# A change to a kernel

A Trainium2 kernel in raw Bass. Each change is traced through the code before it is run; then its result is given, and at the end why.

## The inputs

From the reference program:

~~~python
D_MODEL = 1024
BATCH = 1
SEQ = 1024
DEPTH = 1
DEC_BATCH = 1
DEC_SEQ = 32
PAST_LEN = 1024
CHUNK = 64
N_META = 16
HEAD_DIM = 64
FOX_HEADS = 8
SB_HEADS = 8
FOX_WIDTH = FOX_HEADS * HEAD_DIM
SB_WIDTH = SB_HEADS * HEAD_DIM
Q_BLOCK = 128
NORM_EPS = 1e-6
MASK_VALUE = -1e30
PEER_HEADS = 8
PEER_N_KEYS = 128
PEER_N_EXPERTS = PEER_N_KEYS * PEER_N_KEYS
PEER_DK = 256
PEER_HALF = PEER_DK // 2
PEER_TOPK = 16
PEER_BLOCK = 256
IN_SIZES = (FOX_WIDTH, FOX_WIDTH, FOX_WIDTH, FOX_HEADS, SB_WIDTH, SB_WIDTH, SB_WIDTH, D_MODEL, D_MODEL)
IN_WIDTH = sum(IN_SIZES)
SPLIT_POINTS = tuple(int(s) for s in np.cumsum(IN_SIZES)[:-1])
kernel_name = "gated_fox_stickbreak_peer_stream_step"
_drawn_inputs = setup_inputs
def setup_inputs(seed: int = 0) -> dict:
    key = jax.random.key(seed)
    ks = jax.random.split(key, 24)
    nrm = lambda k, shape, s=1.0: jax.random.normal(k, shape, jnp.float32) * s
    cache_len = N_META + PAST_LEN
    return {
        "x_prompt": nrm(ks[0], (BATCH, SEQ, D_MODEL)),
        "x_sample": nrm(ks[1], (DEC_BATCH, DEC_SEQ, D_MODEL)),
        "cache_fox_k": nrm(ks[2], (DEPTH, DEC_BATCH, cache_len, FOX_HEADS, HEAD_DIM)),
        "cache_fox_v": nrm(ks[3], (DEPTH, DEC_BATCH, cache_len, FOX_HEADS, HEAD_DIM)),
        "cache_fox_logf": jax.nn.log_sigmoid(2.0 + nrm(ks[4], (DEPTH, DEC_BATCH, cache_len, FOX_HEADS), 0.5)),
        "cache_sb_k": nrm(ks[5], (DEPTH, DEC_BATCH, cache_len, SB_HEADS, HEAD_DIM)),
        "cache_sb_v": nrm(ks[6], (DEPTH, DEC_BATCH, cache_len, SB_HEADS, HEAD_DIM)),
        "meta_tokens": nrm(ks[7], (N_META, D_MODEL)),
        "norm_mix": 1.0 + nrm(ks[8], (DEPTH, D_MODEL), 0.02),
        "w_in": nrm(ks[9], (DEPTH, D_MODEL, IN_WIDTH), D_MODEL ** -0.5),
        "b_forget": 2.0 + nrm(ks[10], (DEPTH, FOX_HEADS), 0.1),
        "fox_q_norm": 1.0 + nrm(ks[11], (DEPTH, HEAD_DIM), 0.02),
        "fox_k_norm": 1.0 + nrm(ks[12], (DEPTH, HEAD_DIM), 0.02),
        "w_o_fox": nrm(ks[13], (DEPTH, FOX_WIDTH, D_MODEL), FOX_WIDTH ** -0.5),
        "w_o_sb": nrm(ks[14], (DEPTH, SB_WIDTH, D_MODEL), SB_WIDTH ** -0.5),
        "w_out": nrm(ks[15], (DEPTH, D_MODEL, D_MODEL), D_MODEL ** -0.5),
        "norm_ffn": 1.0 + nrm(ks[16], (DEPTH, D_MODEL), 0.02),
        "w_peer_q": nrm(ks[17], (DEPTH, D_MODEL, PEER_HEADS * PEER_DK), D_MODEL ** -0.5),
        "peer_sub_keys_1": nrm(ks[18], (DEPTH, PEER_N_KEYS, PEER_HALF), PEER_HALF ** -0.5),
        "peer_sub_keys_2": nrm(ks[19], (DEPTH, PEER_N_KEYS, PEER_HALF), PEER_HALF ** -0.5),
        "expert_u": nrm(ks[20], (DEPTH, PEER_N_EXPERTS, D_MODEL), D_MODEL ** -0.5),
        "expert_v": nrm(ks[21], (DEPTH, PEER_N_EXPERTS, D_MODEL), PEER_HEADS ** -0.5),
    }
def setup_inputs(seed=0):
    import zlib
    import numpy as np
    out = dict(_drawn_inputs(seed))
    spreads = {}
    factors = {'cache_fox_logf': 74.27,
     'norm_mix': 2.693,
     'fox_q_norm': 5.33,
     'fox_k_norm': 3.129,
     'norm_ffn': 4.852}
    for name, (base, spread) in spreads.items():
        noise = np.random.default_rng([zlib.crc32(name.encode()), seed]).standard_normal(out[name].shape)
        drawn = base * np.exp(spread * noise) if base else spread * noise
        out[name] = __import__('jax').numpy.asarray(drawn.astype(out[name].dtype))
    for name, factor in factors.items():
        out[name] = (out[name] * factor).astype(out[name].dtype)
    return out
~~~

## The kernel

This version passes the check below. Parts that the changes do not touch are left out, as marked.

~~~python
from contextlib import ExitStack
import concourse.bass as bass
from concourse import mybir
F32 = mybir.dt.float32
F32R = mybir.dt.float32r
BF16 = mybir.dt.bfloat16
U32 = mybir.dt.uint32
ALU = mybir.AluOpType
ACT = mybir.ActivationFunctionType
AX = mybir.AxisListType
P = 128
D = 1024
KD = D // P
HEADS = 8
DH = 64
WID = HEADS * DH
META = 16
NP = META + 1024
NS = 32
PAST = META + 1024
KS = PAST + NS
# ... lines 22 to 27 stand in the diff
BANK = 512
START = 1
NK = 128
TOPK = 16
PAIRS = HEADS // 2
PW = 2 * DH
LOT = 4
# ... lines 35 to 56 stand in the diff
    for which, r0, n, at in parts:
        eng.dma_start(dests[which][at:at + n, :], src[r0:r0 + n, :]).then_inc(sem, 16)
    return 16 * len(parts)
class Chain:
    def __init__(self, eng, sem, base=0):
        self.eng, self.sem, self.base, self.n = eng, sem, base, 0
    def __call__(self, ins):
        self.n += 1
        ins.then_inc(self.sem, 1)
        self.eng.wait_ge(self.sem, self.base + self.n)
QK = (0, 1, 3, 4)
# ... lines 68 to 77 stand in the diff
        self.staged, self.normed, self.turned = {}, {}, {}
        self.s_stored, self.t_stored = {}, {}
        self.all_staged, self.all_turned, self.all_normed, self.all_s, self.all_t = [], [], [], [], []
        staged = normed = turned = 0
        slots, banks = [0] * 4, [0] * NT
        for g, tiles in enumerate(NEW):
# ... lines 84 to 102 left out
            self.all_turned.append(turned)
            self.all_normed.append(normed)
            self.all_s.append(list(slots))
            self.all_t.append(list(banks))
# ... lines 107 to 116 stand in the diff
    return [blocks[i:i + 4] for i in range(0, len(blocks), 4)]
class Plan:
    def __init__(self):
        self.units, self.pairs, self.cks = [], [], []
        self.first, self.end, self.first_pair = [], [], []
        for g, subs in enumerate(WAVES):
# ... lines 123 to 147 left out
        self.turns, at = [], 0
        for u in self.units:
            groups = turn_groups(u[5])
            self.turns.append([(at + i, b) for i, b in enumerate(groups)])
            at += len(groups)
        last = lambda xs, i: max(n for n, u in enumerate(self.units) if u[xs] == i)
        self.pair_last = [last(1, i) for i in range(len(self.pairs))]
# ... lines 155 to 169 stand in the diff
                done += w
# ... lines 171 to 179 stand in the diff
        return j % LOT == 0 or (j % LOT == 1 and j // LOT % 2 == 1)
def merge_steps(tiles):
    steps = [("outputs",), ("y", 0), ("y", 1), ("merged",), ("h", 0), ("h", 1), ("norm",), ("turned",)]
    picks = [(hp, ti) for hp in range(PAIRS) for ti in range(len(tiles))]
    for h in range(HEADS):
        ready = [x for x in picks[:1] if x[0] < h // 2]
        steps.append(("queries", h, ready[0] if ready else None))
        picks = picks[len(ready):]
    steps += [("halves", x) for x in picks]
# ... lines 189 to 198 stand in the diff
    cq = keep["cq"]
    ident, ident_b, masks, iota16 = consts["ident"], consts["ident_b"], consts["masks"], consts["iota16"]
    slots = ALL_SLOTS
    dve_slots = [sum(plan.on_dve(i) for i in range(k)) for k in range(slots + 1)]
    pe_slots = [k - n for k, n in enumerate(dve_slots)]
    with ExitStack() as ctx:
        sb = lambda n, s, d=F32: ctx.enter_context(nc.sbuf_tensor(n, s, d))
        sem = lambda n: ctx.enter_context(nc.semaphore(n))
        uv = [sb(f"uv{i}", [P, 2, D]) for i in range(NU)]
        nr = [sb(f"nr{i}", [P, D]) for i in range(3)]
        held = [sb(f"held{i}", [P, D]) for i in range(2)]
        diag = [sb(f"diag{i}", [P, P]) for i in range(ND)]
        rows_u = sb("rows_u", [P, 4, NK], U32)
        gw = sb("gw", [P, 4, NK])
# ... lines 213 to 217 left out
        rows_pk = sb("rows_pk", [P, NK // 4], U32)
        gw_pk = sb("gw_pk", [P, NK // 4])
        sel = sb("sel", [P, NS])
# ... lines 221 to 229 left out
        at = [0]
# ... lines 231 to 241 left out
        at[0] = ARENA - KINDS * (KS + 10 * PW + 2 * P)
# ... lines 243 to 245 left out
        at[0] = 0
        kt = [[kt0[k], carve(KS)] for k in range(KINDS)]
        vt = [[vt0[k], carve(10, PW)] for k in range(KINDS)]
# ... lines 249 to 253 left out
        at[0] = 0
        wring = [carve(CW) for _ in range(NW)]
        gates_at = at[0]
        gate = [carve(KINDS, D) for _ in range(2)]
# ... lines 258 to 260 left out
        xh = [carve(D) for _ in range(2)]
# ... lines 262 to 264 left out
        rest = [carve(4, NK) for _ in range(2)]
# ... lines 266 to 273 left out
        xt, xr = ot, xh
        at[0] = gates_at
# ... lines 276 to 282 left out
        at[0] = merged_at
        lt = carve(1 + META + 2 * P)[0:HEADS]
        ct = carve(1 + META + 2 * P)[0:HEADS]
        at[0] = project_end
# ... lines 287 to 289 left out
        ls, cs = carve(KS)[0:HEADS], carve(KS)[0:HEADS]
# ... lines 291 to 294 left out
        pv = ctx.enter_context(nc.psum_tensor("pv", [P, D], F32))
        pb = ctx.enter_context(nc.psum_tensor("pb", [P, 6, BANK], F32))
# ... lines 297 to 300 left out
        xt_in, xg_ready = sem("xt_in"), sem("xg_ready")
        xr_in = [sem(f"xr_in{i}") for i in range(2)]
# ... lines 303 to 319 left out
        turned, turned_out = sem("turned_b"), sem("turned_b_out")
        summed_up, o_out = sem("summed_up"), sem("o_out")
        gates_in = [sem(f"gates_in{i}") for i in range(2)]
        x_in = [sem(f"x_in_m{i}") for i in range(2)]
# ... lines 324 to 327 left out
        y_ready, merged = sem("y_ready"), sem("merged")
# ... lines 329 to 332 left out
        h_stored = sem("h_stored")
# ... lines 334 to 339 left out
        uv_in = [sem(f"uv_in{i}") for i in range(NU)]
        dotted, gelu, weighted = sem("dotted"), sem("gelu"), sem("weighted")
# ... lines 342 to 359 stand in the diff
            return PAIRS * plan.tiles[g][0]
        def tiles_to(g):
            return sum(len(x) for x in NEW[:g])
        def chunk_no(g, c):
            return g * (2 * COLS + CHUNKS) + c
        def wait_chunk_used(eng, n):
            g, c = divmod(n, 2 * COLS + CHUNKS)
            used = g * (COLS + 4)
            if c < 2 * COLS:
                if c % 2:
                    eng.wait_ge(proj_ready, proj.staged[g, c // 2, len(NEW[g]) - 1])
# ... lines 371 to 374 left out
            first, nt = plan.tiles[g][0], len(plan.tiles[g])
# ... lines 376 to 379 left out
            elif c < 4:
                eng.wait_ge(y_ready, 2 * first + (c // 2 + 1) * nt)
            else:
                eng.wait_ge(h_ready, 2 * first + (c // 2 - 1) * nt)
        with nc.Block() as block:
            @block.sync
            def _(sp):
                def load_pair(i):
                    g, sub, hp = plan.pairs[i]
# ... lines 389 to 405 stand in the diff
                            here(kt[k][b][:, 0:PAST], key_past[rows, :])
                            here(kt[k][b][:, PAST:KS], key[rows, NP:T])
                            here(vt[k][b][:, 0:8, :], v_past[META:PAST, rows].rearrange("(j p) n -> p j n", p=P))
                            here(vt[k][b][0:META, 8, :], v_past[0:META, rows])
                            here(vt[k][b][0:NS, 9, :], v_s[:, rows])
                def load_ck(i):
                    g, sub, h = plan.cks[i]
# ... lines 413 to 419 stand in the diff
                    wait_chunk_used(sp, n - NW)
                    sp.dma_start(wring[n % NW], io["w_stream"][c]).then_inc(chunk_in[n % NW], 16)
                def load_half(g, c):
                    n = chunk_no(g, c)
                    if n >= NW:
                        wait_chunk_used(sp, n - NW)
# ... lines 426 to 450 stand in the diff
                        sp.dma_start(dram["c_s"], cs).then_inc(c_stored, 16)
                def project(g):
                    if not g:
                        sp.dma_start(g_mix[:], io["norm_mix"]).then_inc(small_in, 16)
                        sp.dma_start(gam[:, 0, :], io["fox_q_norm"].partition_broadcast(P)).then_inc(small_in, 16)
                        sp.dma_start(gam[:, 1, :], io["fox_k_norm"].partition_broadcast(P)).then_inc(small_in, 16)
                        sp.dma_start(bf[:], io["b_forget"].partition_broadcast(P)).then_inc(small_in, 16)
                        sp.dma_start(wff[:], io["w_ff"].rearrange("(k p) n -> p k n", p=P)).then_inc(small_in, 16)
                        sp.dma_start(ls[:, 0:PAST], io["cache_logf_t"]).then_inc(small_in, 16)
# ... lines 460 to 465 stand in the diff
                    for c in range(COLS):
                        for n in (2 * c + NW, 2 * c + 1 + NW):
# ... lines 468 to 485 left out
                for g, tiles in enumerate(plan.tiles):
# ... lines 487 to 493 left out
                    sp.wait_ge(o_out, plan.end[g])
                    for c in range(NW):
# ... lines 496 to 523 stand in the diff
                    if k >= NU:
                        if plan.on_dve(k - NU):
                            pool.wait_ge(summed, dve_slots[k - NU + 1])
                        else:
                            pool.wait_ge(valued, pe_slots[k - NU + 1])
                    pool.indirect_dma_start(out=uv[k % NU][:].rearrange("p a n -> p (a n)"), out_offset=None,
                                            in_=io["expert_uv"][:, :],
                                            in_offset=bass.IndirectOffsetOnAxis(ap=slot_index(k), axis=0)
                                            ).then_inc(uv_in[k % NU], 16)
# ... lines 533 to 560 stand in the diff
            def _(pe):
                def scores(n):
# ... lines 563 to 567 left out
                    for m, c0, c1 in plan.pieces[n]:
                        if m >= 3:
                            kind, count = plan.taken[m - 3]
                            pe.wait_ge(piece_taken[kind], count)
                        masked = c1 > diag_at
                        mm = nc.tensor.matmul(pb[0:r, m % 3, 0:c1 - c0], qt[k][pair % 2][half, tj * P:tj * P + r],
                                              kt[k][pair % 2][half, c0:c1], start=True, stop=not masked)
                        if masked:
                            m0 = max(diag_at, c0)
                            mm = nc.tensor.matmul(pb[0:r, m % 3, m0 - c0:c1 - c0], ident_b[:, 0:r],
                                                  masks[:, k, m0 - diag_at:c1 - diag_at], start=False, stop=True)
                        mm.then_inc(scored, 1)
                def turn(n, group):
# ... lines 581 to 587 left out
                    for j, (slot, c0, w) in enumerate(blocks):
                        mm = nc.tensor.transpose(pb[0:w, 3 + i % 2, j * P:j * P + r], prob[k][plan.kind_no[n] % 2][0:r, c0:c0 + w],
                                                 ident[0:r, 0:r])
                    mm.then_inc(turned, 1)
                def values(n):
# ... lines 593 to 598 left out
                    for j, (slot, c0, w) in enumerate(blocks):
                        mm = nc.tensor.matmul(po[0:r], probt[n % 2][0:w, slot, 0:r],
                                              vt[k][pair % 2][0:w, slot, hh * DH:(hh + 1) * DH],
                                              start=j == 0, stop=j == len(blocks) - 1)
# ... lines 603 to 613 stand in the diff
                        pe.wait_ge(diag_made, n + 1)
                        for c in range(2):
                            mm = nc.tensor.matmul(pv[:, c * BANK:(c + 1) * BANK], diag[n % ND][:],
                                                  uv[k % NU][:, 1, c * BANK:(c + 1) * BANK], start=n == first, stop=n == last)
                        mm.then_inc(valued, 1)
                def fold():
# ... lines 620 to 626 stand in the diff
                        if b:
                            background(b - 1)
                def attend(g):
                    n0, units = plan.first[g], plan.end[g] - plan.first[g]
# ... lines 631 to 640 left out
                def merge(g):
# ... lines 642 to 750 left out
                def project(g):
# ... lines 752 to 758 left out
                    def column_half(c, half):
# ... lines 760 to 762 left out
                        for ti, t in enumerate(tiles):
# ... lines 764 to 769 left out
                            if half:
                                mm.then_inc(proj_ready, 1)
                        if half == 0:
                            mm.then_inc(chunk_used, 1)
                    def turn_column(c, ti):
# ... lines 775 to 781 left out
                        for f in range(4):
                            mm = nc.tensor.transpose(pt[:, f * P:f * P + r], stage[proj.slot(c, ti)][0:r, f * P:(f + 1) * P], ident[0:r, 0:r])
                        mm.then_inc(col_turned, 1)
                    def turn_logs():
                        pe.wait_ge(logf_ready, g + 1)
                        for ti, t in enumerate(tiles):
                            r = rows_of(t)
                            mm = nc.tensor.transpose(pf[0:HEADS, ti * P:ti * P + r], logf[0:r, ti, :], ident[0:r, 0:r])
                        mm.then_inc(lt_ready, 1)
                    def turn_sums():
# ... lines 792 to 798 stand in the diff
                        pe.wait_ge(s_used, banks_before(g))
                        pe.wait_ge(q_out, wave_heads(g))
# ... lines 801 to 814 left out
                for g in range(len(WAVES)):
# ... lines 816 to 820 left out
                    attend(g)
                    merge(g)
# ... lines 823 to 829 stand in the diff
                def magnitudes(n):
# ... lines 831 to 834 left out
                    if i >= 2:
                        before = plan.unit_of[1, i - 2]
                        act.wait_ge(turned, plan.turns[before][-1][0] + 1)
                        act.wait_ge(exponent, i - 1)
                    z, mag = prob[1][i % 2], low[i % 2]
                    for m, c0, c1 in plan.pieces[n]:
                        act.wait_ge(scored, m + 1)
                        nc.scalar.activation(z[0:r, c0:c1], pb[0:r, m % 3, 0:c1 - c0], ACT.Copy)
                        nc.scalar.activation(mag[0:r, c0:c1], pb[0:r, m % 3, 0:c1 - c0], ACT.Abs).then_inc(piece_taken[1], 1)
# ... lines 844 to 978 left out
                def project(g):
# ... lines 980 to 988 left out
                    def store_column(c):
                        for ti, t in enumerate(tiles):
                            r, sem = rows_of(t), s_stored[proj.slot(c, ti)]
                            row = stage[proj.slot(c, ti)]
                            if c == 1:
                                act.wait_ge(normed, proj.normed[g, c, ti])
                                store_rows(act, (io["fk_p"], io["fk_s"]), row, t, sem)
                            elif c in (2, 4, 5):
                                act.wait_ge(staged, proj.staged[g, c, ti])
                                store_rows(act, {2: (io["fv_p"], io["fv_s"]), 4: (io["sk_p"], io["sk_s"]), 5: (io["sv_p"], io["sv_s"])}[c],
# ... lines 999 to 1005 stand in the diff
                            act.wait_ge(col_turned_out, n + 1)
                            for r0, w, at in positions(t):
                                act.dma_start(dram[SCRATCH[c]][:, at:at + w].rearrange("(g p) t -> p g t", p=P),
                                              tst[n % NT].rearrange("p (g t) -> p g t", g=4)[:, :, r0:r0 + w]).then_inc(t_stored[n % NT], 16)
                    def take_column(c, ti):
                        r, slot = rows_of(tiles[ti]), proj.slot(c, ti)
                        act.wait_ge(proj_ready, proj.staged[g, c, ti])
                        if c >= 2:
                            if c - 2 in QK:
                                act.wait_ge(col_turned, proj.turned[g, c - 2, ti] + 1)
# ... lines 1016 to 1080 left out
            def _(dve):
# ... lines 1082 to 1116 left out
                def dot(b):
                    row = normed_row(tile_of(b * LOT))
                    for k in range(b * LOT, (b + 1) * LOT):
                        dve.wait_ge(uv_in[k % NU], 16 * (k // NU + 1))
                        u = uv[k % NU][:, 0, :]
                        nc.vector.tensor_tensor_reduce(out=u, in0=u, in1=row[:], scale=1.0, scalar=0.0, op0=ALU.mult, op1=ALU.add,
                                                       accum_out=dots[b % 2][:, k % LOT:k % LOT + 1]).then_inc(dotted, 1)
                def weigh(b):
# ... lines 1125 to 1127 left out
                    if b >= 2:
                        dve.wait_ge(diag_made, pe_slots[(b - 1) * LOT])
# ... lines 1130 to 1136 stand in the diff
                            continue
# ... lines 1138 to 1163 stand in the diff
                        weigh(b)
                def attend(g):
                    n0, units = plan.first[g], plan.end[g] - plan.first[g]
# ... lines 1167 to 1174 left out
                def top16(values, scores, left, index):
                    rows = range(len(values))
                    first = [mark(nc.vector.max(values[i][:, 0:8], scores[i])) for i in rows]
                    taken = []
                    for i in rows:
                        dve.wait_ge(picked, first[i])
# ... lines 1181 to 1201 left out
                def pick_experts(t, ti, part):
# ... lines 1203 to 1224 left out
                    else:
# ... lines 1226 to 1233 left out
                        dve.wait_ge(picked, last)
                        last = mark(nc.vector.reciprocal(sm[0:r, 1], sm[0:r, 0]))
                        dve.wait_ge(picked, last)
                        last = mark(nc.vector.tensor_tensor(gw[0:r, t % 4].rearrange("p (h k) -> p h k", h=HEADS), ex[0:r],
                                                            sm[0:r, 1].unsqueeze(2).to_broadcast([r, HEADS, TOPK]), ALU.mult))
                        dve.wait_ge(picked, last)
                        dve.sem_inc(named, 1)
                def numbers(r, i):
                    grid = [r, HEADS, TOPK, TOPK]
                    last = mark(nc.vector.tensor_tensor(hit[0:r], caf[0:r, i].unsqueeze(3).to_broadcast(grid),
                                                        iota16[0:r].unsqueeze(1).unsqueeze(1).to_broadcast(grid), ALU.is_equal))
                    dve.wait_ge(picked, last)
                    last = mark(nc.vector.tensor_tensor(hit[0:r], hit[0:r], idf[0:r, i].unsqueeze(2).to_broadcast(grid), ALU.mult))
                    dve.wait_ge(picked, last)
                    last = mark(nc.vector.tensor_reduce(picked_e[0:r, i], hit[0:r], AX.X, ALU.add))
                    dve.wait_ge(picked, last)
                def merge(g):
                    tiles = plan.tiles[g]
                    def merge_rows(c):
# ... lines 1253 to 1259 stand in the diff
                                if k == 0:
                                    ins.then_inc(dve_step, 1)
                                    step.n += 1
                            step(ins)
                            nc.vector.tensor_tensor(gate[ti][0:r, 0, cols], gate[ti][0:r, 0, cols], gate[ti][0:r, 1, cols],
                                                    ALU.add).then_inc(merged, 1)
                    def add_rows(c):
# ... lines 1267 to 1273 stand in the diff
                        dve.wait_ge(g_in, 16 * (g + 1))
                        for ti, t in enumerate(tiles):
                            r = query_rows(t)
                            dve.wait_ge(h_sq, t + 1)
                            nc.vector.tensor_scalar(st[0:r, 1:2], st[0:r, 0:1], 1.0 / D, EPS, ALU.mult, ALU.add).then_inc(h_ms, 1)
# ... lines 1279 to 1281 left out
                            nc.vector.tensor_tensor(nr[t % 3][0:r], nr[t % 3][0:r], g_row[0:r], ALU.mult).then_inc(nr_ready, 1)
                    for s, name in enumerate(merge_steps(tiles)):
# ... lines 1284 to 1291 left out
                        elif name[0] == "halves":
                            pick_halves(g, *name[1])
                        elif name[0] == "experts":
# ... lines 1295 to 1300 stand in the diff
                    def head_norms(c):
                        for ti, t in enumerate(tiles):
                            r = rows_of(t)
                            row = stage[proj.slot(c, ti)][0:r]
# ... lines 1305 to 1307 left out
                            nc.vector.tensor_scalar(hs[0:r, ti, 0, :], hs[0:r, ti, 0, :], 1.0 / DH, EPS, ALU.mult, ALU.add).then_inc(hms, 1)
                        for ti, t in enumerate(tiles):
# ... lines 1310 to 1314 left out
                            nc.vector.tensor_tensor(by_head, by_head, gam[0:r, c, :].unsqueeze(1).to_broadcast([r, HEADS, DH]),
                                                    ALU.mult).then_inc(normed, 1)
# ... lines 1317 to 1378 left out
                for g in range(len(WAVES)):
                    project(g)
                    attend(g)
                    merge(g)
# ... lines 1383 to 1389 stand in the diff
        with nc.Block() as block:
            @block.gpsimd
# ... lines 1392 to 1404 left out
def build(nc, io):
    dram = {
# ... lines 1407 to 1409 left out
    dram = {n: nc.dram_tensor(f"scratch_{n}", list(s), F32, kind="Internal").ap() for n, s in dram.items()}
# ... lines 1411 to 1430 left out
def kernel(**inputs):
    import numpy as np
# ... lines 1433 to 1439 stand in the diff
    blocks = lambda m, w: m.reshape(m.shape[0] // P, P, m.shape[1] // w, w)
    wo = [blocks(a[n][0], BANK).transpose(2, 1, 0, 3).reshape(2, P, CW) for n in ("w_o_fox", "w_o_sb")]
    wout = blocks(a["w_out"][0], BANK).reshape(2, 4, P, 2, BANK).transpose(3, 0, 2, 1, 4).reshape(4, P, CW)
# ... lines 1443 to 1457 left out
    io = {n: nc.dram_tensor(n, list(v.shape), mybir.dt.from_np(v.dtype), kind="ExternalInput").ap() for n, v in arrays.items()}
    for n, shape, _ in OUTPUTS:
        io[n] = nc.dram_tensor(f"out_{n}", list(shape), F32, kind="ExternalOutput").ap()
# ... lines 1461 to 1463 left out
~~~

## The check

Each version is built for the chip and then run in the instruction-level simulator with its race detector on. The run must end, and the outputs must be finite and agree with the reference within bounds. A version can fail by a data race, a semaphore race, a deadlock, NaN or inf, wrong values, a read of memory that it has not written, or a refusal by the build. The simulator fills memory that was never written with NaN and refuses most reads of bytes that still belong to an earlier tile.

## Change 1, to the kernel above

~~~diff
--- before.py
+++ after.py
@@ -22,6 +22,7 @@
 T = NP + NS
 TILES = -(-T // P)
 LAST = T - (TILES - 1) * P
+SAMPLES = 1
 EPS = 1e-6
 MASK = -1e30
 KINDS = 2
@@ -35,22 +36,26 @@
 NU = 10
 ND = 4
 LOTS = NK // LOT
-WAVES = (((0,),), ((1, 2),), ((3, 4),), ((5, 6),), ((7,), (8,)))
+WAVES = (((0,), (1,)), ((2, 3),), ((4, 5),), ((6, 7),), ((8,),))
 CHUNKS = 16
 NW = 3
 CW = 4 * BANK
 ARENA = 22640
 def rows_of(t):
-    return P if t < TILES - 1 else LAST
+    return P if t != SAMPLES else LAST
+def prompt_no(t):
+    return t if t < SAMPLES else t - 1
+def first_row(t):
+    return t * P if t <= SAMPLES else (t - 1) * P + LAST
 def query_rows(t):
-    return P if t < TILES - 1 else NS
+    return P if t != SAMPLES else NS
 def row_parts(t):
-    if t < TILES - 1:
-        return [(0, 0, P, META + t * P)]
+    if t != SAMPLES:
+        return [(0, 0, P, META + prompt_no(t) * P)]
     return [(1, 0, NS, 0), (0, NS, META, 0)]
 def positions(t):
-    if t < TILES - 1:
-        return [(0, P, META + t * P)]
+    if t != SAMPLES:
+        return [(0, P, META + prompt_no(t) * P)]
     return [(0, NS, NP), (NS, META, 0)]
 def store_rows(eng, dests, src, t, sem):
     parts = row_parts(t)
@@ -68,10 +73,10 @@
 COLS = 10
 NT = 4
 SCRATCH = ("q_fox", "k_fox", None, "q_sb", "k_sb")
-NEW = [tuple(t for sub in subs for t in sub) for subs in WAVES[:-1]] + [(TILES - 2,)]
-NEW[0] = (0, TILES - 1)
-SHARE = {"project": 1.9, "attend": 0.56, "outputs": 0.8, "y": 1.5, "merged": 0.8, "h": 1.5, "norm": 0.8, "turned": 0.8,
-         "queries": 1.0, "halves": 1.0, "experts": 0.8}
+NEW = [sum(subs, ()) for subs in WAVES]
+SHARE = {"project": 1.4, "attend": 0.8, "outputs": 0.7, "y": 1.3, "merged": 0.7, "h": 1.3, "norm": 0.7, "turned": 0.7,
+         "queries": 0.9, "halves": 0.9, "experts": 0.75}
+LATE = ("turned", "queries", "halves", "experts")
 ON_VECTOR = {"project": 4, "y": 4, "h": 4, "outputs": 2, "merged": 2, "norm": 2, "turned": 2, "queries": 2, "halves": 0, "experts": 0}
 class Projections:
     def __init__(self):
@@ -107,10 +112,10 @@
     def slot(self, c, ti):
         return c % 2 * 2 + ti
 def keys_of(t):
-    return META + (t + 1) * P if t < TILES - 1 else KS
+    return META + (prompt_no(t) + 1) * P if t != SAMPLES else KS
 def key_blocks(t):
-    if t < TILES - 1:
-        return [(j, META + j * P, P) for j in range(t + 1)] + [(8, 0, META)]
+    if t != SAMPLES:
+        return [(j, META + j * P, P) for j in range(prompt_no(t) + 1)] + [(8, 0, META)]
     return [(j, META + j * P, P) for j in range(8)] + [(8, 0, META), (9, PAST, NS)]
 def turn_groups(t):
     blocks = key_blocks(t)
@@ -155,15 +160,17 @@
         self.ck_last = [max(n for n, u in enumerate(self.units) if u[2] == i and u[-1] == 0) for i in range(len(self.cks))]
         self.pair_loaded, total = [], [0, 0]
         for i, (g, sub, hp) in enumerate(self.pairs):
-            total[i % 2] += 16 * (12 if sub[0] == TILES - 1 else 8)
+            total[i % 2] += 16 * (12 if sub[0] == SAMPLES else 8)
             self.pair_loaded.append(total[i % 2])
         self.tiles = [sum(subs, ()) for subs in WAVES]
         self.lots, self.kind_of = {}, {}
         for g in range(1, len(WAVES)):
             steps = [(("project", g, c), "project", SHARE["project"] * len(NEW[g]) / 2) for c in range(COLS)]
             steps += [(("attend", g, s), "attend", SHARE["attend"]) for s in range(self.end[g] - self.first[g])]
-            steps += [(("merge", g, s), name[0], SHARE[name[0]]) for s, name in enumerate(merge_steps(self.tiles[g]))]
-            first, count = self.tiles[g - 1][0] * LOTS, len(self.tiles[g - 1]) * LOTS
+            steps += [(("merge", g, s), name[0], SHARE[name[0]] * (0.4 if g == 1 and name[0] in LATE else 1))
+                      for s, name in enumerate(merge_steps(self.tiles[g]))]
+            first = first_slot(self.tiles[g - 1][0]) // LOT
+            count = first_slot(self.tiles[g][0]) // LOT - first
             total, done = sum(w for _, _, w in steps), 0
             for step, kind, w in steps:
                 a = first + int(done * count / total + 1e-6)
@@ -171,9 +178,9 @@
                 self.lots[step] = range(a, first + int(done * count / total + 1e-6))
                 for b in self.lots[step]:
                     self.kind_of[b] = kind
-        self.rest = range(self.tiles[-1][0] * LOTS, ALL_SLOTS // LOT)
+        self.rest = range(first_slot(TILES - 1) // LOT, ALL_SLOTS // LOT)
     def on_dve(self, k):
-        j = k % NK
+        j = k
         kind = self.kind_of.get(k // LOT)
         if kind in ON_VECTOR:
             return j % LOT < ON_VECTOR[kind]
@@ -189,10 +196,12 @@
     return steps + [("experts", ti, part) for ti in range(len(tiles)) for part in range(EXPERT_PARTS)]
 EXPERT_PARTS = 5
 ALL_SLOTS = (TILES - 1) * NK + NK // 4
+def first_slot(t):
+    return t * NK if t <= SAMPLES else (t - 1) * NK + NK // 4
+def slots_to(t):
+    return first_slot(t + 1)
 def tile_of(k):
-    return min(k // NK, TILES - 1)
-def slots_to(t):
-    return (t + 1) * NK if t < TILES - 1 else ALL_SLOTS
+    return max(t for t in range(TILES) if first_slot(t) <= k)
 def stream(nc, io, dram, keep, consts):
     plan = Plan()
     proj = Projections()
@@ -342,18 +351,18 @@
         diag_made = sem("diag_made")
         summed, valued = sem("summed"), sem("valued")
         h_in = sem("h_in")
-        packed, sel_made, folded = sem("packed"), sem("sel_made"), sem("folded")
+        packed, sel_made, folded, cleared = sem("packed"), sem("sel_made"), sem("folded"), sem("cleared")
         closed, ended = sem("closed"), sem("ended")
         y_stored = sem("y_stored")
         act_step, dve_step = sem("act_step_b"), sem("dve_step_b")
         def normed_row(t):
-            return nr[t % 3] if t < TILES - 1 else nr[TILES % 3]
+            return nr[t % 3]
         def slot_index(k):
-            t, j = tile_of(k), k - tile_of(k) * NK
-            return rows_u[:, t % 4, j:j + 1] if t < TILES - 1 else rows_pk[:, j:j + 1]
+            t, j = tile_of(k), k - first_slot(tile_of(k))
+            return rows_u[:, t % 4, j:j + 1] if t != SAMPLES else rows_pk[:, j:j + 1]
         def lot_gates(b):
-            t, j = tile_of(b * LOT), b * LOT - tile_of(b * LOT) * NK
-            return gw[:, t % 4, j:j + LOT] if t < TILES - 1 else gw_pk[:, j:j + LOT]
+            t, j = tile_of(b * LOT), b * LOT - first_slot(tile_of(b * LOT))
+            return gw[:, t % 4, j:j + LOT] if t != SAMPLES else gw_pk[:, j:j + LOT]
         def wave_heads(g):
             return g * HEADS
         def banks_before(g):
@@ -389,17 +398,17 @@
                     if i >= 2:
                         sp.wait_ge(summed_up, plan.pair_last[i - 2] + 1)
                     rows = slice(hp * PW, (hp + 1) * PW)
-                    t0, n = sub[0], len(sub)
+                    t0, n = prompt_no(sub[0]), len(sub)
                     for k, (q, key, v_p, v_s, key_past, v_past) in enumerate((
                             (dram["q_fox"], dram["k_fox"], io["fv_p"], io["fv_s"], io["cache_fox_k_t"], io["cache_fox_v"]),
                             (dram["q_sb"], dram["k_sb"], io["sv_p"], io["sv_s"], io["cache_sb_k_t"], io["cache_sb_v"]))):
                         b = i % 2
                         here = lambda dst, src: sp.dma_start(dst, src).then_inc(pair_in[b], 16)
-                        if t0 < TILES - 1:
+                        if sub[0] != SAMPLES:
                             w = keys_of(sub[-1])
                             here(qt[k][b][:, 0:n * P], q[rows, META + t0 * P:META + (t0 + n) * P])
                             here(kt[k][b][:, 0:w], key[rows, 0:w])
-                            here(vt[k][b][:, 0:sub[-1] + 1, :], v_p[META:w, rows].rearrange("(j p) n -> p j n", p=P))
+                            here(vt[k][b][:, 0:t0 + n, :], v_p[META:w, rows].rearrange("(j p) n -> p j n", p=P))
                             here(vt[k][b][0:META, 8, :], v_p[0:META, rows])
                         else:
                             here(qt[k][b][:, 0:NS], q[rows, NP:T])
@@ -413,7 +422,7 @@
                     if i >= 3:
                         sp.wait_ge(minimum, plan.kind_no[plan.ck_last[i - 3]] + 1)
                     w, r = keys_of(sub[-1]), query_rows(sub[0])
-                    src = dram["c_p"] if sub[0] < TILES - 1 else dram["c_s"]
+                    src = dram["c_p"] if sub[0] != SAMPLES else dram["c_s"]
                     sp.dma_start(ck[i % 3][0:r, 0:w], src[h:h + 1, 0:w].to_broadcast([r, w])).then_inc(ck_in[i % 3], 16)
                 def load_chunk(g, c):
                     n = chunk_no(g, 2 * COLS + c)
@@ -426,25 +435,34 @@
                     src = io["w_main"][c % 2 * 4 * P:(c % 2 + 1) * 4 * P, c // 2 * BANK:(c // 2 + 1) * BANK]
                     sp.dma_start(wring[n % NW].rearrange("p (k n) -> p k n", k=4),
                                  src.rearrange("(k p) n -> p k n", p=P)).then_inc(chunk_in[n % NW], 16)
+                def pack_samples():
+                    t = SAMPLES
+                    sp.wait_ge(named, t + 1)
+                    for i in range(4):
+                        part, cols = slice(i * NS, (i + 1) * NS), slice(i * NS, (i + 1) * NS)
+                        sp.dma_start(rows_pk[part, :], rows_u[0:NS, t % 4, cols]).then_inc(packed, 16)
+                        sp.dma_start(gw_pk[part, :], gw[0:NS, t % 4, cols]).then_inc(packed, 16)
+                        if i:
+                            sp.dma_start(nr[t % 3][part, :], nr[t % 3][0:NS, :]).then_inc(packed, 16)
                 def load_rows(g):
                     if g:
                         sp.wait_ge(q_ready, wave_heads(g))
                     for ti, t in enumerate(NEW[g]):
                         r = rows_of(t)
                         sp.dma_start(xt[:, :, ti * P:ti * P + r],
-                                     io["x_t"][:, t * P:t * P + r].rearrange("(k p) n -> p k n", p=P)).then_inc(xt_in, 16)
+                                     io["x_t"][:, first_row(t):first_row(t) + r].rearrange("(k p) n -> p k n", p=P)).then_inc(xt_in, 16)
                     if g:
                         sp.wait_ge(h_stored, 16 * plan.tiles[g][0])
                     for ti, t in enumerate(NEW[g]):
                         r = rows_of(t)
-                        sp.dma_start(xr[ti][0:r], io["x"][t * P:t * P + r, :]).then_inc(xr_in[ti], 16)
+                        sp.dma_start(xr[ti][0:r], io["x"][first_row(t):first_row(t) + r, :]).then_inc(xr_in[ti], 16)
                 def store_forget(g):
                     sp.wait_ge(logf_ready, g + 1)
                     for ti, t in enumerate(NEW[g]):
                         store_rows(sp, (io["logf_p"], io["logf_s"]), logf[:, ti, :], t, v_stored)
                     sp.wait_ge(c_ready, g + 2)
                     if g:
-                        t, n = NEW[g][0], len(NEW[g]) * P
+                        t, n = prompt_no(NEW[g][0]), len(NEW[g]) * P
                         sp.dma_start(dram["c_p"][:, META + t * P:META + t * P + n], ct[:, 1:1 + n]).then_inc(c_stored, 16)
                     else:
                         sp.dma_start(dram["c_p"][:, 0:META + P], ct[:, 1:1 + META + P]).then_inc(c_stored, 16)
@@ -460,6 +478,8 @@
                     load_rows(g)
                     for c in range(NW):
                         load_half(g, c)
+                    if g == 1:
+                        pack_samples()
                     if not g:
                         for i, name in enumerate(("sub_keys_1_t", "sub_keys_2_t")):
                             sp.dma_start(skt[:, i, :], io[name]).then_inc(sk_in, 16)
@@ -496,28 +516,20 @@
                         load_chunk(g, c)
                     for ti, t in enumerate(tiles):
                         r = query_rows(t)
-                        sp.dma_start(gate[ti][0:r], dram["gates"][t * P:t * P + r, :].rearrange("p (k n) -> p k n", k=KINDS)).then_inc(gates_in[ti], 16)
+                        sp.dma_start(gate[ti][0:r], dram["gates"][first_row(t):first_row(t) + r, :].rearrange("p (k n) -> p k n", k=KINDS)).then_inc(gates_in[ti], 16)
                     for ti, t in enumerate(tiles):
                         r = query_rows(t)
-                        sp.dma_start(xh[ti][0:r], io["x"][t * P:t * P + r, :]).then_inc(x_in[ti], 16)
+                        sp.dma_start(xh[ti][0:r], io["x"][first_row(t):first_row(t) + r, :]).then_inc(x_in[ti], 16)
                     sp.dma_start(g_row, io["norm_ffn"].partition_broadcast(P)).then_inc(g_in, 16)
                     for c in range(NW, 8 + NW):
                         load_chunk(g, c)
                     for ti, t in enumerate(tiles):
                         r = query_rows(t)
                         sp.wait_ge(h_added, 2 * tiles[0] + len(tiles) + ti + 1)
-                        sp.dma_start(dram["h"][t * P:t * P + r, :], xh[ti][0:r]).then_inc(h_stored, 16)
+                        sp.dma_start(dram["h"][first_row(t):first_row(t) + r, :], xh[ti][0:r]).then_inc(h_stored, 16)
                     for c in range(8 + NW, CHUNKS):
                         load_chunk(g, c)
                     sp.wait_ge(h_stored, 16 * (tiles[-1] + 1))
-                t = TILES - 1
-                sp.wait_ge(named, TILES)
-                sp.wait_ge(dotted, slots_to(TILES - 3))
-                for i in range(4):
-                    part, cols = slice(i * NS, (i + 1) * NS), slice(i * NS, (i + 1) * NS)
-                    sp.dma_start(rows_pk[part, :], rows_u[0:NS, t % 4, cols]).then_inc(packed, 16)
-                    sp.dma_start(gw_pk[part, :], gw[0:NS, t % 4, cols]).then_inc(packed, 16)
-                    sp.dma_start(normed_row(t)[part, :], nr[t % 3][0:NS, :]).then_inc(packed, 16)
             @block.gpsimd
             def _(pool):
                 def gather(k):
@@ -533,28 +545,28 @@
                 def store_tile(t):
                     r = query_rows(t)
                     pool.wait_ge(ended, t + 1)
-                    dst = io["y_p"][t * P:(t + 1) * P, :] if t < TILES - 1 else io["y_s"]
-                    src = held[t % 2] if t < TILES - 1 else held[(t + 1) % 2]
-                    pool.dma_start(dst, src[0:r]).then_inc(y_stored, 16)
+                    at = prompt_no(t) * P
+                    dst = io["y_p"][at:at + P, :] if t != SAMPLES else io["y_s"]
+                    pool.dma_start(dst, held[t % 2][0:r]).then_inc(y_stored, 16)
                 def load_tile(t):
                     r = query_rows(t)
                     pool.wait_ge(h_stored, 16 * (plan.tiles[[t in x for x in plan.tiles].index(True)][-1] + 1))
                     if t >= 2:
-                        pool.wait_ge(y_stored, 16 * (t - 1 if t < TILES - 1 else t))
-                    dst = held[t % 2] if t < TILES - 1 else held[(t + 1) % 2]
-                    pool.dma_start(dst[0:r], dram["h"][t * P:t * P + r, :]).then_inc(h_in, 16)
+                        pool.wait_ge(y_stored, 16 * (t - 1))
+                    elif t == SAMPLES:
+                        pool.wait_ge(cleared, 1)
+                    pool.dma_start(held[t % 2][0:r], dram["h"][first_row(t):first_row(t) + r, :]).then_inc(h_in, 16)
                 for k in range(slots):
-                    t, j = tile_of(k), k - tile_of(k) * NK
+                    t, j = tile_of(k), k - first_slot(tile_of(k))
                     if j == 0:
-                        if t < TILES - 1:
+                        if t != SAMPLES:
                             pool.wait_ge(named, t + 1)
-                            load_tile(t)
                         else:
-                            pool.wait_ge(packed, 16 * 12)
+                            pool.wait_ge(packed, 16 * 11)
+                        load_tile(t)
                     gather(k)
                     if j == 5 * LOT and t:
                         store_tile(t - 1)
-                load_tile(TILES - 1)
                 store_tile(TILES - 1)
                 pool.wait_ge(y_stored, 16 * TILES)
             @block.tensor
@@ -603,11 +615,13 @@
                     mm.then_inc(summed_up, 1)
                 def background(b):
                     t = tile_of(b * LOT)
+                    if b * LOT == first_slot(SAMPLES + 1):
+                        fold()
                     for k in range(b * LOT, (b + 1) * LOT):
                         if plan.on_dve(k):
                             continue
                         n = pe_slots[k]
-                        first, last = pe_slots[t * NK], pe_slots[slots_to(t)] - 1
+                        first, last = pe_slots[first_slot(t)], pe_slots[slots_to(t)] - 1
                         if n == first and t:
                             pe.wait_ge(ended, t)
                         pe.wait_ge(uv_in[k % NU], 16 * (k // NU + 1))
@@ -620,7 +634,8 @@
                     pe.wait_ge(sel_made, 1)
                     pe.wait_ge(closed, 1)
                     for c in range(2):
-                        mm = nc.tensor.matmul(pb[0:NS, c, :], sel[:], held[(TILES - 1) % 2][:, c * BANK:(c + 1) * BANK], start=True, stop=True)
+                        mm = nc.tensor.matmul(pv[0:NS, c * BANK:(c + 1) * BANK], sel[:], held[SAMPLES % 2][:, c * BANK:(c + 1) * BANK],
+                                              start=True, stop=True)
                     mm.then_inc(folded, 1)
                 def beside(step):
                     for b in plan.lots.get(step, ()):
@@ -792,7 +807,7 @@
                         pe.wait_ge(c_ready, g + 2)
                         at = 1 if g else 1 + META
                         for ti, t in enumerate(tiles):
-                            src = ct[:, at + ti * P:at + (ti + 1) * P] if t < TILES - 1 else cs[:, PAST:KS]
+                            src = ct[:, at + ti * P:at + (ti + 1) * P] if t != SAMPLES else cs[:, PAST:KS]
                             mm = nc.tensor.transpose(pf[0:query_rows(t), ti * HEADS:(ti + 1) * HEADS], src, ident[0:HEADS, 0:HEADS])
                         mm.then_inc(cq_ready, 1)
                     if g:
@@ -823,7 +838,6 @@
                 for b in plan.rest:
                     background(b - 1)
                 background(plan.rest[-1])
-                fold()
             @block.scalar
             def _(act):
                 step = Chain(act, act_step)
@@ -999,7 +1013,7 @@
                                            row, t, sem)
                             elif c >= 6:
                                 act.wait_ge(staged, proj.staged[g, c, ti])
-                                act.dma_start(dram["gates"][t * P:t * P + r, (c - 6) * BANK:(c - 5) * BANK], row[0:r]).then_inc(sem, 16)
+                                act.dma_start(dram["gates"][first_row(t):first_row(t) + r, (c - 6) * BANK:(c - 5) * BANK], row[0:r]).then_inc(sem, 16)
                     def store_turned(c):
                         for ti, t in enumerate(tiles):
                             n = proj.turned[g, c, ti]
@@ -1130,7 +1144,7 @@
                         dve.wait_ge(summed, dve_slots[(b - 1) * LOT])
                     nc.vector.tensor_tensor(w[:], gel[b % 2][:], lot_gates(b), ALU.mult).then_inc(weighted, 1)
                     dve.wait_ge(weighted, b + 1)
-                    if b * LOT - t * NK == LOT and t:
+                    if b * LOT - first_slot(t) == LOT and t:
                         close(t - 1)
                     for k in range(b * LOT, (b + 1) * LOT):
                         if not plan.on_dve(k):
@@ -1138,26 +1152,19 @@
                         n, v = dve_slots[k], uv[k % NU][:, 1, :]
                         if n:
                             dve.wait_ge(summed, n)
-                        if k % NK == 0 and t < TILES - 1:
+                        if n == dve_slots[first_slot(t)]:
                             dve.wait_ge(h_in, 16 * (t + 1))
-                        if k == (TILES - 1) * NK:
-                            nc.vector.tensor_scalar(held[t % 2][:], v, w[:, k % LOT:k % LOT + 1], None, ALU.mult).then_inc(summed, 1)
-                        else:
-                            nc.vector.scalar_tensor_tensor(out=held[t % 2][:], in0=v, scalar=w[:, k % LOT:k % LOT + 1], in1=held[t % 2][:],
-                                                           op0=ALU.mult, op1=ALU.add).then_inc(summed, 1)
+                        nc.vector.scalar_tensor_tensor(out=held[t % 2][:], in0=v, scalar=w[:, k % LOT:k % LOT + 1], in1=held[t % 2][:],
+                                                       op0=ALU.mult, op1=ALU.add).then_inc(summed, 1)
                 def close(t):
                     dve.wait_ge(summed, dve_slots[slots_to(t)])
                     dve.wait_ge(valued, pe_slots[slots_to(t)])
-                    nc.vector.tensor_tensor(held[t % 2][:], held[t % 2][:], pv[:], ALU.add).then_inc(ended, 1)
-                def close_samples():
-                    t = TILES - 1
-                    row, res = held[t % 2], held[(t + 1) % 2][0:NS].rearrange("p (c n) -> p c n", c=2)
-                    dve.wait_ge(valued, pe_slots[ALL_SLOTS])
-                    dve.wait_ge(summed, dve_slots[ALL_SLOTS])
-                    nc.vector.tensor_tensor(row[:], row[:], pv[:], ALU.add).then_inc(closed, 1)
-                    dve.wait_ge(h_in, 16 * TILES)
-                    dve.wait_ge(folded, 1)
-                    nc.vector.tensor_tensor(res, res, pb[0:NS, 0:2, :], ALU.add).then_inc(ended, 1)
+                    ins = nc.vector.tensor_tensor(held[t % 2][:], held[t % 2][:], pv[:], ALU.add)
+                    if t == SAMPLES:
+                        ins.then_inc(closed, 1)
+                        dve.wait_ge(folded, 1)
+                        ins = nc.vector.tensor_copy(held[t % 2][0:NS], pv[0:NS])
+                    ins.then_inc(ended, 1)
                 def lots(step):
                     for b in plan.lots.get(step, ()):
                         dot(b)
@@ -1253,7 +1260,7 @@
                         cols = slice(c * BANK, (c + 1) * BANK)
                         for ti, t in enumerate(tiles):
                             r = query_rows(t)
-                            dve.wait_ge(gates_in[ti], 16 * (g + 1 if ti == 0 else g))
+                            dve.wait_ge(gates_in[ti], 16 * (g + 1))
                             dve.wait_ge(y_ready, 2 * tiles[0] + c * len(tiles) + ti + 1)
                             for k in range(KINDS):
                                 ins = nc.vector.tensor_tensor(gate[ti][0:r, k, cols], gate[ti][0:r, k, cols], pb[0:r, ti * 2 + k, :], ALU.mult)
@@ -1267,7 +1274,7 @@
                         cols = slice(c * BANK, (c + 1) * BANK)
                         for ti, t in enumerate(tiles):
                             r = query_rows(t)
-                            dve.wait_ge(x_in[ti], 16 * (g + 1 if ti == 0 else g))
+                            dve.wait_ge(x_in[ti], 16 * (g + 1))
                             dve.wait_ge(h_ready, 2 * tiles[0] + c * len(tiles) + ti + 1)
                             nc.vector.tensor_tensor(xh[ti][0:r, cols], xh[ti][0:r, cols], pb[0:r, ti * 2 + c, :], ALU.add).then_inc(h_added, 1)
                     def norm():
@@ -1295,6 +1302,7 @@
                             pick_experts(tiles[name[1]], name[1], name[2])
                         lots(("merge", g, s))
                 step(nc.vector.memset(ones[:], 1.0))
+                nc.vector.memset(held[SAMPLES % 2][:], 0.0).then_inc(cleared, 1)
                 nc.vector.tensor_reduce(sel[:], ident[:].rearrange("p (s t) -> p t s", s=4), AX.X, ALU.add).then_inc(sel_made, 1)
                 def project(g):
                     tiles = NEW[g]
@@ -1383,7 +1391,7 @@
                 for b in plan.rest:
                     dot(b)
                     weigh(b)
-                close_samples()
+                close(TILES - 1)
 def constants(nc, consts):
     with ExitStack() as ctx:
         made = ctx.enter_context(nc.semaphore("made"))
@@ -1433,7 +1441,7 @@
     import concourse.bacc as bacc
     from concourse.bass_utils import run_bass_kernel_spmd
     a = {n: np.asarray(x) for n, x in inputs.items()}
-    x = np.concatenate([a["x_prompt"][0], a["x_sample"][0], a["meta_tokens"]], axis=0)
+    x = np.concatenate([a["x_prompt"][0][:P], a["x_sample"][0], a["meta_tokens"], a["x_prompt"][0][P:]], axis=0)
     w_in = a["w_in"][0]
     ff = 3 * WID
     turn = lambda m: m.transpose(1, 0)
~~~

### Trace

1. Hunks in order.
 - Constants: `SAMPLES = 1`, five reordered `WAVES`. `rows_of`, `first_row`, `prompt_no`, `row_parts`, `positions` follow.
 - `NEW`, `SHARE`, `LATE`: wave contents and background pacing.
 - `keys_of`, `key_blocks`, `pair_loaded`: sample test moved.
 - `Plan.lots`, `rest`, `on_dve`, `first_slot`, `slots_to`, `tile_of`: slot numbering.
 - New semaphore `cleared`; `normed_row`, `slot_index`, `lot_gates`.
 - SP: `load_pair`, `load_ck`, `pack_samples` (rows_pk, gw_pk, nr[1], `packed`), x/gates/h rows.
 - Pool: `store_tile`, `load_tile`, `packed` count 11.
 - PE: `fold` moved into `background`, output now in `pv`.
 - DVE: `weigh`, `close`, `held[1]` memset, `gates_in`/`x_in` counts.
 - Host: `x` reordered.

2. Row numbering. T = 1040+32 = 1072, TILES = 9, LAST = 48. `first_row`: 0→0, 1→128, 2→176, 8→944, ending at 1072. The host concatenates 128 + 32 + 16 + 896 rows, the same order. `dram["h"]` now reaches row 1072, where it formerly reached 1056. Its shape line is left out, so the bound cannot be confirmed; `dram["gates"]` already held 48 rows at 1024.

3. Slot numbering. `first_slot`: 0, 128, 160, 288, ..., 8→928, 9→1056 = ALL_SLOTS. `tile_of(159)` = 1 and `tile_of(160)` = 2. Lots of tile 1 are 32..39 and `rest` is 232..263. Boundaries are multiples of 8 lots, so the parity test in `on_dve` is unaffected by dropping `% NK`.

4. Does every tile have DVE and PE slots? `weigh` waits on `h_in` only at its first DVE slot, and `close` reads `pv`. Wave 1 with 32 attend units (two tiles, eight heads, two kinds; the construction is left out): 14 + 25.6 + 7.3 + 0.28 + 2.88 + 0.72 + 3.0 = 53.78 of weight for 40 lots, 0.744 each. Lot 31 falls in "merged", 32 and 33 in the two "h" steps, 34 in "turned", 37..39 in experts. Slot 128 is on DVE (`"h": 4`), lot 34 has two PE slots, and experts are all PE. Tile 8 starts in `rest`, where `j % LOT == 0` is DVE. The wait is therefore executed for tile 1 and `pv` is written.

5. Is `nr` reused too early? Tile 3 takes `nr[0]` at wave 1's norm step. Tile 0 is lots 0..31, and lot 31 runs at "merged", two kinds of step earlier. Tile 4 takes `nr[1]` in wave 2, after lot 39. Tile 5 takes `nr[2]`; tile 2 ends at lot 71, while wave 2's norm lies near lot 86. The readers finish in time. This is what the 0.4 factor on `LATE` protects.

6. `pack_samples`. SP waits `named >= 2` inside `project(1)`. DVE raises that in `merge(0)`, which needs no later SP load of wave 1. DMAs: four rows_pk, four gw_pk, three nr, 11 in all; Pool waits `16 * 11`, the complete total, as the Trainium skill's DMA page demands when several DMAs share a semaphore. DVE's `dot` waits `uv_in`, issued by Pool after `packed`, so nr and gw_pk are ordered too. Sources are rows 0:32, which tile 1 filled. The partition 0:32 rows stay in place in nr, and the copies hit other partitions.

7. `held[1]`. The memset increments `cleared`; `load_tile(1)` waits for it, then writes rows 0:32; DVE waits `h_in >= 32` before accumulating. Rows 32:128 are zero, hence no NaN. `load_tile(2)` wants `y_stored >= 16`, and store 0 is issued at slot 148. `load_tile(3)` wants 32; store 1 is issued at slot 180. Both come before those loads in the Pool queue, or at least before their slot positions (160, 288).

8. `close(1)` and fold. `weigh(41)` (164−160 = LOT) adds `pv` into held[1] and raises `closed`; PE multiplies `sel` [128,32] by held[1] into `pv[0:32]`, two banks of 512; `folded`; DVE copies 32 rows to held; `ended` = 2. The next `pv` writer waits `ended >= 2` through `n == first and t`. `pv` and `held` accesses are thus ordered both ways, so no bank collision. `start=True` opens a fresh group; tile 1's group ended at lot 39.

9. Can fold deadlock? PE enters it at `background(40)`, issued when `beside` meets lot 41. DVE's `close` follows `weighted` of lot 41. Gather 167 needs slot 157 consumed, which is lot 39; `weigh(41)` needs `diag_made` only up to slot 160. ACT's diagonals for lot 41 may await PE, but DVE has already passed gelu 41 then. Inside the background chain there is no cycle.

10. Outside it: wave 2 weighs 64.1 for 64 lots, so lot 40 is at column 0 and lot 41 at column 1 of project. Previously `project` lots had no PE slot, so PE did not wait there on DVE in the same step; now it does, and DVE in turn waits `folded`. If PE called `beside` between the halves of column 1 while ACT's gelu followed `take_column(1, ..)`, a cycle would result. The loop bodies of `project` on PE, ACT and DVE are left out; nothing printed shows such a placement. At second-tile boundaries the `ended` wait already has this same-lot shape, in attend or merge.

11. Attention of samples in wave 0. `NEW[0]` was (0,8) and is (0,1), so the sample projections and caches `c_s` are produced in wave 0 as before. The `c_stored` wait is left out. `load_pair` counts 12 DMAs for samples: q, kt twice, vt three times, per kind. For prompts, `w = META + (prompt_no+1)*P` gives `t0+n` blocks, matching `vt[:, 0:t0 + n]`. Wave 1: t0 = 1, n = 2, three blocks.

12. Counts in merge: waves 0..3 have two tiles, so `gates_in[1]` and `x_in[1]` reach 16*(g+1). `h_added` base 2*tiles[0] = 4g fits four increments per wave. `store_tile` writes 32 rows to `y_s` for tile 1; the final waits are `ended` 9 and `y_stored` 144.

13. Weighing. No printed line yields a fault. The riskiest new access is DVE's copy from `pv[0:NS]` into `held[1]`, closed by `dve.wait_ge(folded, 1)` with `pe.wait_ge(closed, 1)` on the other side. The remaining doubt is the fold's place in project and the hidden extent of `dram["h"]`. A pass is forecast, with deadlock the next most likely.

Verdict before the run: it passes the check (chance of passing: 77 in 100).

### Result

The version passed the check. It also gave the right result on a Trainium2 chip.

## Why change 1 passed

A near version deadlocked:

~~~text
DeadlockException: Deadlock detected!
simulate(): machine quiescent with 17 timeline(s) still parked — deadlock:
  core 0 I-15104: parked on SemWait { wait: SyncWait { sync_type: semaphore, id: 199, ant_name: Some("dotted"), wait_mode: sem_ge_imm, wait_value: Some(172), wait_reg: None }, receive_overhead_ns: 4 }
  core 0 I-1668: parked on SemWait { wait: SyncWait { sync_type: semaphore, id: 203, ant_name: Some("summed"), wait_mode: sem_ge_imm, wait_value: Some(97), wait_reg: None }, receive_overhead_ns: 8 }
[cut]
~~~

From that version to this one:

~~~diff
--- before.py
+++ after.py
@@ -616,4 +616,6 @@
                 def background(b):
                     t = tile_of(b * LOT)
+                    if b * LOT == first_slot(SAMPLES + 1):
+                        fold()
                     for k in range(b * LOT, (b + 1) * LOT):
                         if plan.on_dve(k):
@@ -622,6 +624,4 @@
                         first, last = pe_slots[first_slot(t)], pe_slots[slots_to(t)] - 1
                         if n == first and t:
-                            if t - 1 == SAMPLES:
-                                fold()
                             pe.wait_ge(ended, t)
                         pe.wait_ge(uv_in[k % NU], 16 * (k // NU + 1))
~~~

The weakest point is the sample fold. `close(1)` runs inside `weigh(41)` and waits `dve.wait_ge(folded, 1)`, while lots 40 to 52 lie in wave 2's project steps, where `ON_VECTOR` gives all four slots to DVE. No PE slot of tile 2 exists before lot 53, in attend.

`if b * LOT == first_slot(SAMPLES + 1):` keeps it right: it tests the lot, before any `on_dve` skip, so `background(40)` folds when PE meets lot 41, in column 1.

The near version put `fold()` under `if n == first and t:`, reached only at a tile's first PE slot, so not before lot 53. The message fits. DVE has dotted 42 lots, 168, and a waiter wants `dotted` 172, lot 42. By recount, DVE slots before lot 41 number 96: 40 + 28 + 8 + 2 + 8 + 2 + 4 + 4. A waiter, likely Pool wanting slot 164 freed, wants `summed` 97. Both fit DVE stopped after `dot(41)` and before lot 41's first accumulation, the stretch of `weigh(41)` that holds `close(1)`; DVE's own parked instruction is not printed. PE likely waited in project for DVE's later work; its parked instruction is not printed.

The rule comes from the code: a wait must not depend on an increment that its own engine's later work must precede.

The trace in hindsight. Steps 8 to 10 decided it: they place the fold at `background(40)` and find the same-step dependence in project. They did not say why a fold tied to tile 2's first PE slot would hang.

Step 10 is false in "At second-tile boundaries the ended wait already has this same-lot shape": for tile 1, `close(0)` is at lot 33, while the first PE slot is in lot 34, so PE waits when it meets lot 35.

Step 9 is false in "ACT's diagonals for lot 41 may await PE": lot 41 is a project lot with all four slots on DVE, so it has no diagonals. The conclusion of that step does not depend on it.

Steps 2, 10 and 11 rested on left-out lines: the extent of `dram["h"]`, the project bodies and the `c_stored` wait. The pass settles these for the simulator, and the chip run separately gave the right result.

To carry over. When one engine's mid-stream step waits for a fold on another, check that the fold hangs on the lot number rather than on the first slot that engine owns, and count which steps give that engine no slots.
